# A change to a kernel

A Trainium2 kernel in Tile. Each change is traced through the code before it is run; then its result is given, and at the end why.

## The inputs

From the reference program:

~~~python
D_MODEL = 1024
BATCH = 1
SEQ = 1024
DEPTH = 1
HEAD_DIM = 64
BRANCH_WIDTH = D_MODEL // 2
A_GROUPS = ((128, 1), (512, 4), (2048, 16))
A_HEADS = BRANCH_WIDTH // HEAD_DIM
B_HEADS = BRANCH_WIDTH // HEAD_DIM
B_KV_HEADS = B_HEADS // 4
M_HEADS = 4
M_HEAD_DIM = BRANCH_WIDTH // M_HEADS
N_MEM = 256
GRID_W = 64
ROPE_THETA = 10000.0
Q_BLOCK = 128
NORM_EPS = 1e-6
NEG_INF = -1e30
N_BRANCHES = 3
A_QKV = 3 * len(A_GROUPS) * A_HEADS * HEAD_DIM
B_Q = B_HEADS * HEAD_DIM
B_KV = B_KV_HEADS * HEAD_DIM
M_Q = M_HEADS * M_HEAD_DIM
SPLIT_SIZES = (A_QKV, B_Q, B_KV, B_KV, M_Q, BRANCH_WIDTH, BRANCH_WIDTH, BRANCH_WIDTH, N_BRANCHES * D_MODEL)
IN_WIDTH = A_QKV + B_Q + 2 * B_KV + M_Q + 3 * BRANCH_WIDTH + N_BRANCHES * D_MODEL
kernel_name = 'hybrid_dilated_axial_memory_block'
_drawn_inputs = setup_inputs
def setup_inputs(seed: int = 0) -> dict:
    key = jax.random.key(seed)
    ks = jax.random.split(key, 16)
    nrm = jax.random.normal
    f32 = jnp.float32
    return {
        'x': nrm(ks[0], (BATCH, SEQ, D_MODEL), f32),
        'mem': nrm(ks[1], (BATCH, N_MEM, D_MODEL), f32),
        'g_pre': 1.0 + 0.05 * nrm(ks[2], (DEPTH, D_MODEL), f32),
        'w_in': nrm(ks[3], (DEPTH, D_MODEL, IN_WIDTH), f32) * D_MODEL ** -0.5,
        'b_merge': 0.1 * nrm(ks[4], (DEPTH, N_BRANCHES * D_MODEL), f32),
        'q_norm': 1.0 + 0.05 * nrm(ks[5], (DEPTH, HEAD_DIM), f32),
        'k_norm': 1.0 + 0.05 * nrm(ks[6], (DEPTH, HEAD_DIM), f32),
        'g_mem': 1.0 + 0.05 * nrm(ks[7], (DEPTH, D_MODEL), f32),
        'w_mem_kv': nrm(ks[8], (DEPTH, D_MODEL, 2 * M_Q), f32) * D_MODEL ** -0.5,
        'w_br_a': nrm(ks[9], (DEPTH, BRANCH_WIDTH, D_MODEL), f32) * BRANCH_WIDTH ** -0.5,
        'w_br_b': nrm(ks[10], (DEPTH, BRANCH_WIDTH, D_MODEL), f32) * BRANCH_WIDTH ** -0.5,
        'w_br_m': nrm(ks[11], (DEPTH, BRANCH_WIDTH, D_MODEL), f32) * BRANCH_WIDTH ** -0.5,
        'w_out': nrm(ks[12], (DEPTH, D_MODEL, D_MODEL), f32) * D_MODEL ** -0.5,
        'g_post': 1.0 + 0.05 * nrm(ks[13], (DEPTH, D_MODEL), f32),
    }
def setup_inputs(seed=0):
    import zlib
    import numpy as np
    out = dict(_drawn_inputs(seed))
    spreads = {}
    factors = {'q_norm': 10.486, 'k_norm': 3.782, 'g_mem': 8.0, 'w_br_a': 5.11}
    for name, (base, spread) in spreads.items():
        noise = np.random.default_rng([zlib.crc32(name.encode()), seed]).standard_normal(out[name].shape)
        drawn = base * np.exp(spread * noise) if base else spread * noise
        out[name] = __import__('jax').numpy.asarray(drawn.astype(out[name].dtype))
    for name, factor in factors.items():
        out[name] = (out[name] * factor).astype(out[name].dtype)
    return out
~~~

## The kernel

This version passes the check below. Parts that the changes do not touch are left out, as marked.

~~~python
from contextlib import ExitStack
import numpy as np
import concourse.bass as bass
import concourse.tile as tile
from concourse import mybir
from concourse._compat import with_exitstack
F32 = mybir.dt.float32
R = mybir.dt.float32r
AF = mybir.ActivationFunctionType
OP = mybir.AluOpType
AX = mybir.AxisListType
D = 1024
S = 1024
NT = 8
P = 128
EPS = 1e-6
HD = 64
DIL = (1, 4, 16)
C_ID, C_GP, C_GM, C_BM, C_END = 0, 130, 138, 146, 426
B_COS, B_SIN, B_QN, B_QS, B_KN, B_KS = 0, 512, 170, 234, 298, 362
M_SCALE = 128 ** -0.5
def key_blocks(g):
    if g == 2:
        return [(c, 128) for c in range(0, S, 128)]
    L = S // DIL[g]
    out = []
    for c0 in range(0, S, L):
        out.append((c0, 64))
        out += [(c0 + o, 128) for o in range(64, L - 64, 128)]
        out.append((c0 + L - 64, 64))
    return out
def window(g, T):
    if g == 2:
        return T * 128, T * 128 + 128, 256
    L = S // DIL[g]
    c0 = (T * 128) // L * L
    lo = max(T * 128 - 64, c0)
    hi = min(T * 128 + 192, c0 + L)
    return lo, hi, lo - (T * 128 - 64)
@with_exitstack
def block(ctx: ExitStack, tc: tile.TileContext, x, xT, memT, cst, msk, bcst, tabA, gpost,
          wu, wb, wmem, wbr, wout, out):
    nc = tc.nc
    V, A, G, PE = nc.vector, nc.scalar, nc.gpsimd, nc.tensor
    const = ctx.enter_context(tc.tile_pool(name="const", bufs=1))
    hp = ctx.enter_context(tc.tile_pool(name="hp", bufs=16))
    wp = ctx.enter_context(tc.tile_pool(name="wp", bufs=2))
    ps = ctx.enter_context(tc.tile_pool(name="ps", bufs=1, space=bass.MemoryType.PSUM))
    dram = ctx.enter_context(tc.tile_pool(name="dram", bufs=1, space=bass.MemoryType.DRAM))
    def psd():
        return ps.tile([P, 512], F32, name="d", tag="d", bufs=2)
    bank = {}
    def phase_psum(name, s2=0, s1=0, t=0, o=0):
        assert 2 * s2 + s1 + t + o <= 6
        bank["n"] = (s2, s1, t, o)
        bank["pool"] = tc.tile_pool(name=name, bufs=1, space=bass.MemoryType.PSUM, reuse_waits="tile")
        bank["p"] = bank["pool"].__enter__()
    def end_psum():
        bank["pool"].__exit__(None, None, None)
    def pss():
        return bank["p"].tile([P, 2, 512], F32, name="sc", tag="s2", bufs=bank["n"][0])
    def pss1():
        return bank["p"].tile([P, 512], F32, name="s1", tag="s1", bufs=bank["n"][1])
    def pst():
        return bank["p"].tile([P, 4, 128], F32, name="tr", tag="t", bufs=bank["n"][2])
    def pso():
        return bank["p"].tile([P, 512], F32, name="ov", tag="o", bufs=bank["n"][3])
    phase_psum("ps_m", s1=3, t=2, o=1)
    cs = const.tile([P, C_END], F32, name="cs")
    nc.sync.dma_start(cs, cst)
    ident = cs[:, C_ID:C_ID + 128]
    ones = const.tile([P, 1], F32, name="ones")
    V.memset(ones, 1.0)
    mhalf = const.tile([P, 16], F32, name="mhalf")
    V.memset(mhalf, -0.5)
    rb = const.tile([P, S], F32, name="rb")
    rcol = const.tile([P, NT], F32, name="rcol")
    nrcol = const.tile([P, NT], F32, name="nrcol")
    rsq = const.tile([P, NT], F32, name="rsq")
    hbm = const.tile([P, 24], F32, name="hbm")
    V.tensor_scalar(hbm, cs[:, C_BM:C_BM + 24], 0.5, None, op0=OP.mult)
    def split(dst_h, dst_l, src):
        A.activation(dst_h, src, AF.Copy)
        V.tensor_tensor(dst_l, src, dst_h.bitcast(F32), op=OP.subtract)
    extra = []
    def load_w(src, n=1024):
        if extra:
            extra.append(extra.pop(0))
        raw = (extra[0] if extra else wp).tile([P, 1024], F32, name="wr", bufs=WR)
        nc.sync.dma_start(raw[:, :n], src)
        wh = wp.tile([P, 1024], R, name="wh")
        wl = wp.tile([P, 1024], R, name="wl")
        split(wh[:, :n], wl[:, :n], raw[:, :n])
        k = n // 128
        return (wh[:, :n].rearrange("p (k f) -> p k f", k=k),
                wl[:, :n].rearrange("p (k f) -> p k f", k=k))
    def passes(out_ps, terms):
        n = len(terms)
        for i, (a, b) in enumerate(terms):
            PE.matmul(out_ps, a, b, start=i == 0, stop=i == n - 1)
    def rstd_of(dst, ssq, n, post=None):
        G.tensor_scalar(dst, ssq, 1.0 / n, EPS, op0=OP.mult, op1=OP.add)
        w = dst.shape[-1]
        G.tensor_tensor(dst, dst, mhalf[:, :w], op=OP.pow)
        if post is not None:
            G.tensor_scalar(dst, dst, post, None, op0=OP.mult)
    ctx.enter_context(tc.manual_schedule(engines={mybir.EngineType.PE}))
    hh = [hp.tile([P, S], R, name=f"hh{k}", tag="big") for k in range(8)]
    hl = [hp.tile([P, S], R, name=f"hl{k}", tag="big") for k in range(8)]
    def dense(w, half, dst):
        wh, wl = w
        t = slice(half * 512, half * 512 + 512)
        for k in range(8):
            PE.matmul(dst, wh[:, k, :], hh[k][:, t], start=k == 0, stop=False)
            yield 216
            PE.matmul(dst, wh[:, k, :], hl[k][:, t], start=False, stop=False)
            yield 216
            PE.matmul(dst, wl[:, k, :], hh[k][:, t], start=False, stop=k == 7)
            yield 216
# ... lines 120 to 122 left out
    def prepare(n):
        if n == len(queue) and n in early and n not in ready:
            ready[n] = early[n]()
        if n < len(queue) and n not in ready:
            ready[n] = queue[n][0]()
    done = [0]
    def run_items(count):
        for _ in range(count):
            n = done[0]
            prepare(n)
            prepare(n + 1)
            yield from queue[n][1](ready.pop(n))
            done[0] += 1
    def cost_items(count):
        return sum(q[2] for q in queue[done[0]:done[0] + count])
    def weave(count, att=None, att_cost=0.0, lead=1.0, prio=ATT_PRIO):
# ... lines 139 to 142 left out
        while live_d or live_a:
            if live_d and (not live_a or a / att_cost >= min(1.0, d / dc * lead)):
                try:
                    d += next(dg)
# ... lines 147 to 155 left out
    UNIT = 48 * 216.0
    def add_unit(src, evac):
        def gen(w):
            for half in range(2):
                p = psd()
                yield from dense(w, half, p)
                evac(half, p)
        queue.append((lambda: load_w(src), gen, UNIT))
    fp = {}
    thd = dram.tile([24, P, S], F32, name="thd")
    spilled = set()
    def add_filler(j):
        spilled.add(j)
        def evac(half, p):
            th = fp["p"].tile([P, 512], F32, name="fth", bufs=2)
            V.tensor_tensor(th, p, rb[:, half * 512:half * 512 + 512], op=OP.mult)
            A.activation(th, th, AF.Tanh, scale=0.5, bias=hbm[:, j:j + 1])
            nc.sync.dma_start(thd[j, :, half * 512:half * 512 + 512], th)
        add_unit(wu[U_M + j], evac)
    def add_gate(i, p_):
        def evac(half, p):
            th = fp["p"].tile([P, 512], F32, name="fth", bufs=2)
            V.tensor_tensor(th, p, rb[:, half * 512:half * 512 + 512], op=OP.mult)
            A.activation(p, th, AF.Tanh, scale=0.5)
            V.scalar_tensor_tensor(th, p, 1.0, th, op0=OP.add, op1=OP.mult)
            nc.sync.dma_start(g2d[i, p_, :, half * 512:half * 512 + 512], th)
        add_unit(wu[U_G + 4 * i + p_], evac)
    g2d = dram.tile([3, 4, P, S], F32, name="g2d")
    od = dram.tile([3, 4, P, S], F32, name="od")
    lbd = dram.tile([8, S], F32, name="lbd")
    rld = dram.tile([8, S], F32, name="rld")
    std = dram.tile([4, 2, 3, 2, S], F32, name="std")
    wgd = dram.tile([4, 2, 3, S], F32, name="wgd")
    tsd = dram.tile([4, 4, P, 2, 512], F32, name="tsd")
    def pool(name, side="left"):
        p = tc.tile_pool(name=name, bufs=1, side=side, reuse_waits="tile")
        return p, p.__enter__()
    def close(p):
        p.__exit__(None, None, None)
# ... lines 195 to 198 left out
    KS = kvl.tile([P, 2, S], R, name="KS")
    VS = kvl.tile([P, NT, 2, 64], F32, name="VS")
    kmh = ml.tile([P, 4, 256], R, name="kmh")
    kml = ml.tile([P, 4, 256], R, name="kml")
    vmh = ml.tile([P, 2, 4, 128], R, name="vmh")
    vml = ml.tile([P, 2, 4, 128], R, name="vml")
    xk = [st.tile([P, S], F32, name=f"xk{k}") for k in range(8)]
    acc = st.tile([P, S], F32, name="acc")
    def cols_of(col, acc, n):
        p = pst()
        for T in range(n):
            PE.transpose(p[:, T, :], acc[:, T * 128:T * 128 + 128], ident)
        V.tensor_reduce(col, p[:, :n], axis=AX.X, op=OP.add)
    def rows_of(col, n):
        p = pst()
        for T in range(n):
            PE.transpose(p[:, T, :], col[:, T:T + 1].to_broadcast([P, 128]), ident)
        return p[:, :n].rearrange("p a b -> p (a b)")
    def x_tile(k):
        g = cs[:, C_GP + k:C_GP + k + 1]
        for e in range(2):
            t = slice(e * 512, e * 512 + 512)
            A.activation(hh[k][:, t], xk[k][:, t], AF.Copy, scale=g)
            V.scalar_tensor_tensor(hl[k][:, t], xk[k][:, t], g, hh[k][:, t].bitcast(F32), op0=OP.mult, op1=OP.subtract)
    def x_sq(k):
        if k == 0:
            A.activation(acc, xk[k], AF.Square)
        else:
            A.activation(xk[k], xk[k], AF.Square)
            V.tensor_tensor(acc, acc, xk[k], op=OP.add)
    def fetch_wb(c0):
        raws = []
        for i in range(2):
            raw = wp.tile([P, 1024], F32, name="wr", bufs=WR)
            raws.append(raw.rearrange("p (k f) -> p k f", k=4))
        return raws, mb.tile([P, 8, 256], R, name="wbh"), mb.tile([P, 8, 256], R, name="wbl")
    def load_wb(c0):
        raws, th, tl = fetch_wb(c0)
        for i in range(2):
            nc.sync.dma_start(raws[i], wb[:, 4 * i:4 * i + 4, c0:c0 + 256])
            split(th[:, 4 * i:4 * i + 4], tl[:, 4 * i:4 * i + 4], raws[i])
        return th, tl
    def proj_tok(w, T, dst):
        th, tl = w
        t = slice(T * 128, T * 128 + 128)
        for k in range(8):
            PE.matmul(dst, hh[k][:, t], th[:, k], start=k == 0, stop=False)
            yield 109
            PE.matmul(dst, hl[k][:, t], th[:, k], start=False, stop=False)
            yield 109
            PE.matmul(dst, hh[k][:, t], tl[:, k], start=False, stop=k == 7)
            yield 109
    def qk_norm_rope(p, nh, T, Ct, St, post, dst):
        w = nh * 64
        t1 = mb.tile([P, 256], F32, name="t1b", bufs=2)
        t2 = mb.tile([P, 256], F32, name="t2b", bufs=2)
        A.activation(t2[:, :w], p[:, :w], AF.Square)
        ss = mb.tile([P, 4], F32, name="ssb", bufs=2)
# ... lines 257 to 270 left out
    def k_norm(p, T):
# ... lines 272 to 274 left out
        ss = st.tile([P, 2, 2], F32, name="kss", bufs=4)
# ... lines 276 to 287 left out
    def kv_out(n, kn):
        tp = pst()
        for t in range(2):
            PE.transpose(tp[:, t, :], kn[:, t].rearrange("p a b -> p (a b)"), ident)
        kd = KS[:, :, n * 256:n * 256 + 256]
        for kv in range(2):
            src = tp[kv * 64:kv * 64 + 64, 0:2, :].rearrange("p t q -> p (t q)")
            A.activation(kd[0:64, kv], src, AF.Copy)
            if kv:
                A.activation(kd[64:128, kv], src, AF.Copy)
            V.tensor_tensor(kd[64:128, kv], src, kd[kv * 64:kv * 64 + 64, kv].bitcast(F32), op=OP.subtract)
    def kv_proj():
        banks = [pss1(), pss1(), pss1(), pso()]
        th, tl = wkv
        for k in range(8):
            if k == 7:
                rstd_cols()
            for T in range(NT):
                dst = banks[T // 2][:, T % 2 * 256:T % 2 * 256 + 256]
                t = slice(T * 128, T * 128 + 128)
                for i, (a, b) in enumerate([(hh[k][:, t], th[:, k]), (hl[k][:, t], th[:, k]), (hh[k][:, t], tl[:, k])]):
                    PE.matmul(dst, a, b, start=k == 0 and T % 2 == 0 and i == 0, stop=k == 7 and T % 2 == 1 and i == 2)
        return banks
    def rstd_cols():
        for i in range(2):
            cols_of(rcol[:, 4 * i:4 * i + 4], acc[:, i * 512:i * 512 + 512], 4)
        rstd_of(rcol, rcol, D)
        G.tensor_tensor(rsq, rcol, rcol, op=OP.mult)
        G.tensor_scalar(rsq, rsq, 1.0 / HD, None, op0=OP.mult)
        fp["rstd"] = G.tensor_scalar(nrcol, rcol, -1.0, None, op0=OP.mult)
    mh, mlo, mm, part, kns = [], [], [], [], []
    def mem_prep(c):
        if c == 0:
            mm.extend(st.tile([P, 256], F32, name=f"macc{i}") for i in range(2))
        mh.append(st.tile([P, 4, 256], R, name=f"mh{c}", tag=f"xk{2 + c}"))
        mlo.append(st.tile([P, 4, 256], R, name=f"ml{c}", tag=f"xk{4 + c}"))
# ... lines 324 to 332 left out
    def kn_mult(n):
        t1, ss = part[n]
        kn = st.tile([P, 2, 2, 64], F32, name="kn", bufs=4)
        kns.append(kn)
        V.tensor_tensor(kn, t1, ss[:, :, :, None].to_broadcast([P, 2, 2, 64]), op=OP.mult)
        for t in range(2):
            T = 2 * n + t
            vv = banks[n].rearrange("q (t h d) -> q t h d", t=2, h=4)[:, t, 2:4]
            r = rcol[:, T:T + 1]
            A.activation(VS[:, T], vv, AF.Copy, scale=r)
    def kv_gen(banks):
        def src(n):
            return banks[n].rearrange("q (t h d) -> q t h d", t=2, h=4)[:, :, 0:2], 2 * n
        for i in range(2):
            kt.append(st.tile([P, 4, 2, 2, 64], F32, name=f"kt{i}", tag=f"xk{6 + i}"))
# ... lines 348 to 358 left out
    def b_q(c, w):
        for T in range(NT):
            p = psd() if T % 2 else pss1()
            yield from proj_tok(w, T, p[:, 0:256])
            qk_norm_rope(p, 4, T, tabs["Cq"], tabs["Sq"], -0.125, QN[T][:, 4 * c:4 * c + 4])
    PROJ = 8 * 24 * 109.0
    raws, *wkv = fetch_wb(512)
    def load_wkv(i):
        nc.sync.dma_start(raws[i // 2][:, i % 2 * 2:i % 2 * 2 + 2], wb[:, 2 * i:2 * i + 2, 512:768])
    def split_wkv(i):
        split(wkv[0][:, 2 * i:2 * i + 2], wkv[1][:, 2 * i:2 * i + 2], raws[i // 2][:, i % 2 * 2:i % 2 * 2 + 2])
# ... lines 370 to 375 left out
    bt = st.tile([P, 1024], F32, name="bt")
    nc.sync.dma_start(bt, bcst)
    ET = mybir.EngineType
# ... lines 379 to 381 left out
    for nm in ("Ck", "Sk", "Cq", "Sq"):
        tabs[nm] = (st if nm[1] == "k" else mb).tile([P, NT, 64], F32, name=nm)
    def table(nm, src, gv, E):
        E.tensor_tensor(tabs[nm], bt[:, src:src + 512].rearrange("p (t d) -> p t d", t=NT),
                        cs[:, gv:gv + 64][:, None, :].to_broadcast([P, NT, 64]), op=OP.mult)
# ... lines 387 to 401 left out
    for c in range(2):
        t = st.tile([P, 4, 256], F32, name=f"mt{c}", tag=f"xk{c}")
# ... lines 404 to 414 left out
    def mem_norm_a():
        mm.append(st.tile([P, 2], F32, name="col"))
        cols_of(mm[2], mm[0], 2)
        with tc.high_priority(offset=200):
            rstd_of(mm[2], mm[2], D)
    def mem_norm_b():
        mm.append(st.tile([P, 256], F32, name="mbc"))
        V.tensor_copy(mm[3], rows_of(mm[2], 2))
    def kv_prep(u):
        raw = wp.tile([P, 1024], F32, name="wr", bufs=WR)
        nc.sync.dma_start(raw, wmem[u])
        wh = wp.tile([P, 1024], R, name="wh")
        wl = wp.tile([P, 1024], R, name="wl")
        A.activation(wh, raw, AF.Copy)
        V.tensor_tensor(wl, raw, wh.bitcast(F32), op=OP.subtract)
        return wh.rearrange("p (k f) -> p k f", k=8), wl.rearrange("p (k f) -> p k f", k=8)
    def kv_evac(u, p):
        t = st.tile([P, 256], F32, name="kvt", bufs=2)
        V.scalar_tensor_tensor(t, p[:, 0:256], -M_SCALE if u < 4 else 1.0, mm[3], op0=OP.mult, op1=OP.mult)
        if u < 4:
            split(kmh[:, u], kml[:, u], t)
        else:
            def tail():
                tp = pst()
                for j in range(2):
                    PE.transpose(tp[:, j, :], t[:, j * 128:j * 128 + 128], ident)
                split(vmh[:, :, u - 4, :], vml[:, :, u - 4, :], tp[:, 0:2, :])
            late.append(tail)
    def add_kv(u):
        def gen(w):
            wh, wl = w
            p = psd()
            for k in range(8):
                if u == 0 and k == MN_A:
                    mem_norm_a()
                if u == 0 and k == MN_B:
                    mem_norm_b()
                for i, (a, b) in enumerate([(wh[:, k, :], mh[k // 4][:, k % 4]), (wh[:, k, :], mlo[k // 4][:, k % 4]), (wl[:, k, :], mh[k // 4][:, k % 4])]):
                    PE.matmul(p[:, 0:256], a, b, start=k == 0 and i == 0, stop=k == 7 and i == 2)
                    yield 109
                if u and k == KV_K and late:
                    late.pop()()
            kv_evac(u, p)
        queue.append((lambda: kv_prep(u), gen, 24 * 109.0))
    MQ = {}
    def mq_unit(h):
        def evac(half, p):
            if half == 0:
                MQ[h] = (mt_.tile([P, S], R, name="mqh", bufs=1), mt_.tile([P, S], R, name="mql", bufs=1))
            qh, ql = MQ[h]
            t = slice(half * 512, half * 512 + 512)
            split(qh[:, t], ql[:, t], p)
            if late:
                late.pop()()
        add_unit(wu[U_MQ + h], evac)
    for u in range(8):
        add_kv(u)
    mq_unit(0)
    weave(8)
    close(startp)
    qp, ql_ = pool("qn")
    QN = [ql_.tile([P, 8, 64], F32, name=f"qn{T}") for T in range(NT)]
    mtp, mt_ = pool("mt")
    fp["p"] = mt_
    def m_att(h):
        qh, ql = MQ[h]
        for _ in range(4):
            yield 250
        st = {}
        def scores(n):
            sv = pss1().rearrange("p (t k) -> p t k", t=2)
            nm = mt_.tile([P, 2], F32, name="mnm", bufs=3)
            l = mt_.tile([P, 2], F32, name="mls", bufs=3)
            pm = mt_.tile([P, 2, 256], F32, name="pm", bufs=2)
            for j in range(2):
                t = slice((2 * n + j) * 128, (2 * n + j) * 128 + 128)
                passes(sv[:, j], [(qh[:, t], kmh[:, h]), (qh[:, t], kml[:, h]), (ql[:, t], kmh[:, h])])
            V.tensor_reduce(nm, sv, axis=AX.X, op=OP.min)
            V.tensor_tensor(nm, nm, rcol[:, 2 * n:2 * n + 2], op=OP.mult)
            for j in range(2):
                A.activation(pm[:, j], sv[:, j], AF.Exp, scale=nrcol[:, 2 * n + j:2 * n + j + 1], bias=nm[:, j:j + 1],
                             accum_out=l[:, j:j + 1])
            rl = mt_.tile([P, 2], F32, name="mrl", bufs=4)
            V.reciprocal(rl, l)
            for j in range(2):
                V.tensor_scalar(pm[:, j], pm[:, j], rl[:, j:j + 1], None, op0=OP.mult)
            st[n] = pm
        def trans(n):
            pm = st[n]
            tp = pst().rearrange("p (k t) q -> p k t q", k=2)
            for kt in range(2):
                for j in range(2):
                    PE.transpose(tp[:, kt, j, :], pm[:, j, kt * 128:kt * 128 + 128], ident)
            ph = mt_.tile([P, 2, 256], R, name="mph", bufs=2)
            pl = mt_.tile([P, 2, 256], R, name="mpl", bufs=2)
            split(ph, pl, tp.rearrange("p k t q -> p k (t q)"))
            st[n] = (ph, pl)
        def pv(n):
            ph, pl = st.pop(n)
            o = pso()
            terms = []
            for kt in range(2):
                terms += [(vmh[:, kt, h], ph[:, kt]), (vmh[:, kt, h], pl[:, kt]), (vml[:, kt, h], ph[:, kt])]
            passes(o[:, 0:256], terms)
            om = mt_.tile([P, 256], F32, name="om", bufs=2)
            A.activation(om, o[:, 0:256], AF.Copy)
            nc.sync.dma_start(od[2, h, :, n * 256:n * 256 + 256], om)
        for n in range(7):
            if n < 4:
                scores(n)
            yield 654
            if 0 <= n - 2 < 4:
                trans(n - 2)
            yield 436
            if 0 <= n - 3 < 4:
                pv(n - 3)
            yield 654
    M_COST = 1000.0 + 7 * (654 * 2 + 436.0)
    queue.append((lambda: load_wb(0), lambda w: b_q(0, w), PROJ))
    mq_unit(1)
    queue.append((lambda: load_wb(256), lambda w: b_q(1, w), PROJ))
    mq_unit(2)
    mq_unit(3)
    add_gate(2, 2)
    early[len(queue)] = lambda: load_w(wu[U_G + 11])
    weave(1)
    weave(2, m_att(0), M_COST, 1.2)
    weave(2, m_att(1), M_COST, 1.2)
    weave(1, m_att(2), M_COST, 1.0)
    weave(1, m_att(3), M_COST, 1.0)
    close(mtp)
    close(mbp)
    close(mlp)
    end_psum()
    phase_psum("ps_b", s1=2, t=3, o=1)
    with tc.tile_pool(name="ba", bufs=1, reuse_waits="tile") as ba:
        fp["p"] = ba
        QQ = {}
        def q_prep(T):
            if T:
                QQ[T] = (ba.tile([P, 8, 128], R, name="QH", bufs=2), ba.tile([P, 8, 128], R, name="QL", bufs=2))
            QH, QL = [v.rearrange("p (j e) q -> p e j q", e=2) for v in QQ[T]]
            tp = pst()
            for j in range(4):
                PE.transpose(tp[:, j, :], QN[T][:, 2 * j:2 * j + 2].rearrange("p a b -> p (a b)"), ident)
            for e in range(2):
                a, b = slice(e * 64, e * 64 + 64), slice(64 - e * 64, 128 - e * 64)
                A.activation(QH[a, e], tp[a], AF.Copy)
                A.activation(QH[b, e], tp[a], AF.Copy)
            for e in range(2):
                a = slice(e * 64, e * 64 + 64)
                V.tensor_tensor(QL[0:64, e], tp[a], QH[a, e].bitcast(F32), op=OP.subtract)
        KB = ba.tile([P, 2, S], R, name="KB")
        QQ[0] = (ba.tile([P, 8, 128], R, name="QH", bufs=2), ba.tile([P, 8, 128], R, name="QL", bufs=2))
        lh = ba.tile([P, 512], R, name="blh")
        ll = ba.tile([P, 512], R, name="bll")
        lsum = [ba.tile([P, 512], F32, name=f"bl{i}") for i in range(2)]
        one = ba.tile([P, 1], R, name="one")
        nmt = [ba.tile([P, 68], F32, name=f"bnm{i}") for i in range(2)]
        def b_const():
            G.tensor_scalar(KB[64:68], ones[64:68, :, None].to_broadcast([4, 2, S]), -1.0, None, op0=OP.mult)
            G.tensor_copy(KB[0:64], KS[0:64].bitcast(F32))
            G.tensor_copy(one, ones)
            for t in nmt:
                V.memset(t, 0.0)
        half = [slice(0, 512), slice(512, 1024)]
        def token_block(k):
            tb = [ba.tile([P, 512], F32, name=f"tb{j}", bufs=1) for j in range(4)]
            def whole(dst, i, e):
                return lambda: V.tensor_tensor(dst, hh[i][:, half[e]].bitcast(F32), hl[i][:, half[e]].bitcast(F32), op=OP.add)
            def sub(dst, x, y):
                return lambda: V.tensor_tensor(dst, x, y, op=OP.subtract)
            def store(j, src):
                def fn():
                    h = ba.tile([P, 512], R, name="tbh", bufs=2)
                    l = ba.tile([P, 512], R, name="tbl", bufs=2)
                    split(h, l, src)
                    for x, part in enumerate((h, l)):
                        nc.sync.dma_start(tsd[j, k, :, x], part.bitcast(F32))
                return fn
            b11, b12, b22, b21 = tb
            return [whole(b12, k, 1), whole(b11, k, 0), sub(b11, b12, b11), store(0, b11),
                    whole(b22, k + 4, 1), sub(b12, b22, b12), store(2, b12),
                    sub(b22, b22, b11), store(1, b22), whole(b21, k + 4, 0), sub(b21, b21, b22), store(3, b21)]
        def b_att():
            st = {}
            blocks = []
            def row_max(i, x):
                T, kv = divmod(i, 2)
                j, c = divmod(x, 2)
                if x == 0:
                    st[i] = dict(n=ba.tile([P, 4, 2], F32, name="bn2", bufs=2))
                QH, _ = QQ[T]
                s = pst().rearrange("p a b -> p (a b)")
                PE.matmul(s, QH[:, kv * 4 + j], KS[:, kv, c * 512:c * 512 + 512], start=True, stop=True)
                fp["last"] = V.tensor_reduce(st[i]["n"][:, j, c:c + 1], s, axis=AX.X, op=OP.min)
                if x == 7:
                    V.tensor_tensor(nmt[i % 2][:, 64:68], st[i]["n"][:, :, 0], st[i]["n"][:, :, 1], op=OP.min)
            def shift(i):
                T, kv = divmod(i, 2)
                tp = pst()
                PE.transpose(tp[0:68, 0, :], nmt[i % 2], ident)
                V.tensor_tensor(QQ[T][1][64:68, 4 * kv:4 * kv + 4], tp[64:68, 0:1, :].to_broadcast([4, 4, 128]),
                                ident[64:68, 64:68, None].to_broadcast([4, 4, 128]), op=OP.mult)
            def scores(i, kt):
                T, kv = divmod(i, 2)
                d = st[i]
                QH, QL = QQ[T]
                s = pss1()
                t, h = slice(kt * 128, kt * 128 + 128), slice(4 * kv, 4 * kv + 4)
                PE.matmul(s, KS[:, kv, t], QH[:, h], start=True, stop=False)
                PE.matmul(s, KB[0:68, kv, t], QL[0:68, h], start=False, stop=True)
                pp = ba.tile([P, 512], F32, name="bp", bufs=BP)
                A.activation(pp, s, AF.Exp, scale=-1.0)
                if kt == 1:
                    G.tensor_tensor(lsum[i % 2], d[0], pp, op=OP.add)
                elif kt > 1:
                    G.tensor_tensor(lsum[i % 2], lsum[i % 2], pp, op=OP.add)
                d[kt] = pp
            def pv(i):
                T, kv = divmod(i, 2)
                d = st[i]
                o = pso()
                for kt in range(NT):
                    e = kt % 2
                    PE.matmul(o[e * 64:e * 64 + 64], VS[:, kt, kv], d.pop(kt), start=kt < 2, stop=kt >= NT - 2)
                d["ob"] = ba.tile([64, 512], F32, name="obt", bufs=2)
                A.activation(d["ob"], o[64:128], AF.Copy)
                V.tensor_tensor(d["ob"], d["ob"], o[0:64], op=OP.add)
                split(lh, ll, lsum[i % 2])
            def final(i):
                T, kv = divmod(i, 2)
                d = st.pop(i)
                lt = pst().rearrange("p a b -> p (a b)")[0:1]
                passes(lt, [(one, x) for x in (lh, ll)])
                lr = ba.tile([1, 512], F32, name="blr", bufs=2)
                A.activation(lr, lt, AF.Copy)
                nc.sync.dma_start(lbd[4 * kv:4 * kv + 4, T * 128:T * 128 + 128], lr.rearrange("p (j q) -> p j q", j=4))
                ob = d["ob"]
                for j in range(4):
                    h = kv * 4 + j
                    nc.sync.dma_start(od[1, h // 2, (h % 2) * 64:(h % 2) * 64 + 64, T * 128:T * 128 + 128],
                                      ob[:, j * 128:j * 128 + 128])
            b_const()
            q_prep(0)
            yield 436
            for _ in range(6):
                yield 300
            for n in range(128 + LAG_F + 8):
                if n < 128:
                    i, x = divmod(n, 8)
                    row_max(i, x)
                    if n in (16, 40, 64, 88):
                        blocks += token_block((n - 16) // 24)
                    if blocks and 2 <= x <= 6:
                        with tc.issue_after(fp["last"].ins):
                            blocks.pop(0)()
                    yield 216
                    if i % 2 and i < 15 and x == 4:
                        q_prep((i + 1) // 2)
                        yield 436
                else:
                    yield END_PAD
                if n % 8 == LAG_S % 8 and 0 <= n - LAG_S < 128:
                    shift((n - LAG_S) // 8)
                    yield 109
                m = n - LAG_T
                if m < 0:
                    yield START_PAD
                elif m < 128:
                    scores(*divmod(m, 8))
                    yield 432
                m = n - LAG_P
                if 0 <= m < 128 and m % 8 == 7:
                    pv(m // 8)
                    yield 8 * 432
                m = n - LAG_F
                if m >= 0 and m % 8 == 7 and m < 128:
                    final(m // 8)
                    yield 432
        B_COST = 128 * 1080.0 + 16 * (218 + 432 + 109) + 1800 + LAG_T * START_PAD + (LAG_F + 8) * END_PAD
        ng = 0
        for i in (2, 1, 0):
            for p_ in range(4):
                if (i, p_) not in ((2, 0), (2, 1), (2, 2)) + GATES_A:
                    add_gate(i, p_)
                    ng += 1
        for j in FILL_B:
            add_filler(j)
            ng += 1
        early[len(queue)] = lambda: load_w(wu[2])
        weave(ng, b_att(), B_COST, B_LEAD, B_PRIO)
        rl = ba.tile([P, 64], F32, name="rl")
        nc.sync.dma_start(rl, lbd.rearrange("h (a b) -> (h a) b", b=64))
        V.reciprocal(rl, rl)
        nc.sync.dma_start(rld.rearrange("h (a b) -> (h a) b", b=64), rl)
    close(qp)
    close(kvp)
    end_psum()
    phase_psum("ps_a", s1=4, t=2)
    pss1()
    cbp, cb = pool("cb", "right")
    abp, ab = pool("ab")
    with tc.tile_pool(name="aa", bufs=1, reuse_waits="tile") as aa:
        fp["p"] = aa
        mask = aa.tile([P, 384], F32, name="mask")
        nc.sync.dma_start(mask, msk)
        tab = aa.tile([P, 2, S], F32, name="tab")
        nc.sync.dma_start(tab, tabA)
        vd = aa.tile([P, 2, 4, 2, 64], F32, name="vda")
        G.memset(vd, 0.0)
        V.tensor_tensor(tab[:, 0], tab[:, 0], rb, op=OP.mult)
        G.tensor_tensor(tab[:, 1], tab[:, 1], rb, op=OP.mult)
        def half_of(ap, half, g):
            if g == 0:
                return ap[:, half * 512:half * 512 + 512]
            n = S // DIL[g] // 2
            return ap.rearrange("p (r u) -> p r u", r=DIL[g])[:, :, half * n:half * n + n]
        def classes(ap, g):
            return ap if g == 0 else ap.rearrange("p (u r) -> p r u", r=DIL[g])
        OPS = {}
        def rope_half(o, half, p, scale, g):
            t = slice(half * 512, half * 512 + 512)
            t1 = ab.tile([P, 512], F32, name="t1a", bufs=3)
            t2 = ab.tile([P, 512], F32, name="t2a", bufs=3)
            cos, sin = tab[:, 0, t], tab[:, 1, t]
            def mult(out, x, y):
                if scale is None:
                    return V.tensor_tensor(out, x, y, op=OP.mult)
                return V.scalar_tensor_tensor(out, x, scale, y, op0=OP.mult, op1=OP.mult)
            for a in range(4):
                i, j = slice(32 * a, 32 * a + 32), slice(32 * (a ^ 1), 32 * (a ^ 1) + 32)
                mult(t2[i], p[j], sin[j])
            fp["last"] = mult(t1, p, cos)
            G.tensor_tensor(half_of(o, half, g), classes(t1, g), classes(t2, g), op=OP.add)
        def add_a(p_, g):
            base = (p_ * 3 + g) * 3
            d = OPS[p_, g] = {}
            def qk_evac(name, scale):
                def evac(half, p):
                    if half == 0:
                        d[name] = ab.tile([P, S], F32, name=f"a{name}", bufs=2)
                    rope_half(d[name], half, p, scale, g)
                return evac
            def v_evac(half, p):
                if half == 0:
                    d["vt"] = aa.tile([P, S], F32, name="vta", bufs=1)
                vt = d["vt"]
                n = S // DIL[g]
                rv = rb[:, half * 512:half * 512 + 512]
                if g == 0:
                    dst = vt[:, half * 512:half * 512 + 512]
                else:
                    r = DIL[g]
                    dst = vt.rearrange("p (r u) -> p r u", r=r)[:, :, half * (n // 2):(half + 1) * (n // 2)]
                    p, rv = [v.rearrange("p (u r) -> p r u", r=r) for v in (p, rv)]
                fp["last"] = V.tensor_tensor(dst, p, rv, op=OP.mult)
                if half == 1 and g < 2:
                    for h in range(2):
                        hs = slice(h * 64, h * 64 + 64)
                        for e in range(2):
                            src = vt[hs].rearrange("p (r u) -> p r u", r=DIL[g])[:, :, e * (n - 64):e * (n - 64) + 64]
                            G.tensor_copy(vd[hs, e, :DIL[g], h], src)
            units = [(base, qk_evac("q", -0.125)), (base + 1, qk_evac("k", None)), (base + 2, v_evac)]
            for u, evac in units if base else units[::-1]:
                add_unit(wu[u], evac)
        def item(p_, g):
            blocks = key_blocks(g)
            d, st, raws = {}, {}, {}
            full = [i for i, b in enumerate(blocks) if b[1] == 128]
            part = [i for i, b in enumerate(blocks) if b[1] == 64]
            order = full + part
            pos = {b: i for i, b in enumerate(order)}
            def values(i0):
                if i0 == 0:
                    d["vs"] = aa.tile([P, 12, 2, 64], F32, name="avs", bufs=1)
                vs, vt = d["vs"], d["ops"]["vt"]
                grp = order[i0:i0 + 4]
                tp = pst()
                for j, b in enumerate(grp):
                    c, m = blocks[b]
                    if m == 128:
                        src = vt[:, c:c + m]
                    else:
                        src = vd[:, int(c % (S // DIL[g]) > 0), c // (S // DIL[g])].rearrange("p z u -> p (z u)")
                    PE.transpose(tp[:, j, :], src, ident)
                n = len(grp)
                A.activation(vs[:, i0:i0 + n].rearrange("p b h d -> p b (h d)"), tp[:, :n], AF.Copy)
            def blocks_of(T):
                lo, hi, _ = window(g, T)
                return [(i, c - lo, m) for i, (c, m) in enumerate(blocks) if lo <= c < hi]
            def scores(b):
                if b == 0:
                    d["ops"] = OPS.pop((p_, g))
                    d["lx"] = aa.tile([P, 2, NT], F32, name="lxa", bufs=2)
                    d["sts"] = cb.tile([P, 2, 2, NT], F32, name="sts", bufs=2)
                qa, ka = d["ops"]["q"], d["ops"]["k"]
                for j in range(4):
                    T = 4 * b + j
                    lo, hi, _ = window(g, T)
                    n = hi - lo
                    if j % 2 == 0:
                        banks = [pss1(), pss1()]
                    raws[T] = [x[:, j % 2 * 256:j % 2 * 256 + n] for x in banks]
                    for h in range(2):
                        hs = slice(h * 64, h * 64 + 64)
                        PE.matmul(raws[T][h], qa[hs, T * 128:T * 128 + 128], ka[hs, lo:hi], start=True, stop=True)
            def soft(T):
                lo, hi, mo = window(g, T)
                n = hi - lo
                sts, lx, sv = d["sts"], d["lx"], raws.pop(T)
                pr = aa.tile([P, 576], F32, name="pra", bufs=5)
                for h in range(2):
                    src = pr[:, h * n:h * n + n]
                    bias = sts[:, h, 0, T:T + 1]
                    moved = n == 192 and (h == 0) == (blocks_of(T)[0][2] == 64)
                    raw = pr[:, 384:576] if moved else src
                    fp["last"] = V.tensor_tensor_reduce(raw, sv[h], mask[:, mo:mo + n], 1.0, 3.0e38, OP.add, OP.min, bias)
                    if moved:
                        a, c = (64, 0) if h == 0 else (0, 128)
                        A.activation(src[:, h * 64:h * 64 + 128], raw[:, a:a + 128], AF.Exp, scale=-1.0, bias=bias,
                                     accum_out=sts[:, h, 1, T:T + 1])
                        A.activation(src[:, 128 - h * 128:192 - h * 128], raw[:, c:c + 64], AF.Exp, scale=-1.0,
                                     bias=bias, accum_out=lx[:, h, T:T + 1])
                    else:
                        A.activation(src, raw, AF.Exp, scale=-1.0, bias=bias, accum_out=sts[:, h, 1, T:T + 1])
                st[T] = pr
            def trans(T):
                lo, hi, mo = window(g, T)
                n = hi - lo
                pr = st[T]
                kb = blocks_of(T)
                tp = pst()
                pp = aa.tile([P, 4, 128], F32, name="app", bufs=6)
                terms = [[], []]
                def add(slot, h, i):
                    terms[h].append((pos[i], h, pp[:, slot]))
                if n == 192:
                    f, e = [[b[0] for b in kb if b[2] == m][0] for m in (128, 64)]
                    for slot, c in enumerate((0, 256, 128)):
                        PE.transpose(tp[:, slot, :], pr[:, c:c + 128], ident)
                    for h in range(2):
                        add(h, h, f)
                        add(2, h, e)
                    k = 3
                else:
                    k = 0
                    for i, c, m in kb:
                        for h in range(2):
                            PE.transpose(tp[:, k, :], pr[:, h * n + c:h * n + c + 128], ident)
                            add(k, h, i)
                            k += 1
                A.activation(pp[:, :k], tp[:, :k], AF.Copy)
                st[T] = terms
            def pv(b):
                if b == 0:
                    d["og"] = OG[p_, g] = cb.tile([P, S], F32, name="og", bufs=4)
# ... lines 872 to 888 left out
            def stats():
# ... lines 890 to 898 left out
                sr = cb.tile([32, 128], F32, name="sr", bufs=1)
# ... lines 900 to 927 left out
        def joined(*pieces):
            pieces = [x for x in pieces if x]
            return (lambda: [fn() for fn, _ in pieces]), sum(c for _, c in pieces)
        def plan(it, pre, nxt):
            out = []
            def combining(T):
                if todo and T == STEP_T[-len(todo)]:
                    with tc.issue_after(fp["last"].ins):
                        todo.pop(0)()
            def ready():
                if pre and pre["key"][1] == 2:
                    todo.extend(combine(pre["key"][0], [OG.pop((pre["key"][0], x)) for x in range(3)]))
            if it and not pre:
                out.append(it["scores"][0])
            for T in range(NT if it else 4):
                if T == 2 and pre:
                    out += [(lambda: None, 300.0), pre["stats"]]
                if it and 4 <= T < 4 + len(it["values"]):
                    out += [(lambda: None, 300.0), it["values"][T - 4]]
                if it:
# ... lines 948 to 954 left out
                if T == 3:
                    out.append(joined(pre and pre["pv"][1], it and it["scores"][1]))
                    if pre and it:
                        out.append((ready, 0.0))
                if T == 7:
                    out.append(joined(it["pv"][0], nxt and nxt["scores"][0]))
            return out
        def run(pieces):
            for fn, cost in pieces:
                yield cost
                fn()
        OG = {}
        def combine(p_, ogs):
            c = {}
            wgt = [None] * 3
            def load(g):
                wgt[g] = (ab if p_ < 3 else cb).tile([P, S], F32, name="wgt", bufs=3 if p_ < 3 else 1)
                for h in range(2):
                    nc.sync.dma_start(wgt[g][h * 64:h * 64 + 64], wgd[p_, h, g:g + 1].to_broadcast([64, S]))
            def fetch():
                c["t"] = cb.tile([P, 3, 2, 16], F32, name="cpt", bufs=1)
                for h in range(2):
                    nc.sync.dma_start(c["t"][h * 64:h * 64 + 64], std[p_, h].rearrange("g s (i e) -> i g s e", e=16))
            def weights():
                cpt = c["t"]
                mn = cb.tile([P, 16], F32, name="cmn", bufs=2)
                V.tensor_tensor(mn, cpt[:, 0, 0], cpt[:, 1, 0], op=OP.min)
                V.tensor_tensor(mn, mn, cpt[:, 2, 0], op=OP.min)
                eg = cb.tile([P, 3, 16], F32, name="ceg", bufs=1)
                V.tensor_tensor(eg, cpt[:, :, 0], mn[:, None, :].to_broadcast([P, 3, 16]), op=OP.subtract)
                A.activation(eg, eg, AF.Exp, scale=-1.0)
                dn = cb.tile([P, 3, 16], F32, name="cdn", bufs=1)
                V.tensor_tensor(dn, eg, cpt[:, :, 1], op=OP.mult)
                ds_ = cb.tile([P, 16], F32, name="cds", bufs=2)
# ... lines 989 to 996 left out
            def weigh(g):
                wv = wgt[g].rearrange("p (b a) -> p a b", b=16)
                ogv = ogs[g].rearrange("p (a b) -> p a b", b=16)
                V.tensor_tensor(ogv, ogv, wv, op=OP.mult)
                if g < 2 and p_ == 3:
                    load(g + 1)
                if g:
                    G.tensor_tensor(ogs[0], ogs[0], ogs[g], op=OP.add)
                if g == 2:
                    nc.sync.dma_start(od[0, p_], ogs[0])
# ... lines 1007 to 1009 left out
        BL = {n: {} for n in range(len(pairs))}
        def load_pair(n, u):
            BL[n][u] = wp.tile([P, 1024], F32, name="wr", bufs=WR)
            nc.sync.dma_start(BL[n][u], wu[U_M + pairs[n][u]])
        def own_blocks(n):
            wh = wp.tile([P, 1024], R, name="wh")
            wl = wp.tile([P, 1024], R, name="wl")
            split(wh, wl, BL[n][0])
            for j in range(2):
                BL[n][("A11", "A12")[j]] = wh[:, half[j]], wl[:, half[j]]
        half = [slice(0, 512), slice(512, 1024)]
        def first_blocks():
            load_pair(0, 0)
            load_pair(0, 1)
            own_blocks(0)
        TB, WHOLE = {}, {}
        def token_tiles(nm, tiles):
            for t in tiles:
                k = len(TB.setdefault(nm, []))
                WHOLE[nm, k] = t
                TB[nm].append([t[:, half[x]] for x in range(2)])
        def load_block(nm, ks=None):
            for k in ks or range(len(TB[nm])):
                src = tsd[int(nm[1]) - 1, k]
                if (nm, k) in WHOLE:
                    nc.sync.dma_start(WHOLE[nm, k].bitcast(F32), src.rearrange("p x t -> p (x t)"))
                else:
                    for x in range(2):
                        nc.sync.dma_start(TB[nm][k][x].bitcast(F32), src[:, x])
        todo = []
        STEP_T = (4, 6, 0, 2, 5)
# ... lines 1041 to 1045 left out
        for n in range(len(seq)):
# ... lines 1047 to 1053 left out
            if last:
                token_tiles("T2", [ab.tile([P, S], R, name="wgt", bufs=3) for k in range(3)])
                spare = [ab.tile([P, 512], R, name=f"t{j}a", bufs=3) for j in (1, 2) for k in range(3)]
                TB["T2"].append(spare[0:2])
                TB["T3"] = [spare[2:4], spare[4:6]]
                token_tiles("T3", [ab.tile([P, S], R, name=f"a{c}", bufs=2) for c in "qk"])
# ... lines 1060 to 1072 left out
    SF = [sr.tile([P, 512], F32, name=f"sf{j}") for j in range(4)]
    token_tiles("T1", [ab.tile([P, S], R, name=f"a{c}", bufs=2) for c in "qk"])
    token_tiles("T1", [t1l.tile([P, S], R, name=f"T1{k}") for k in (2, 3)])
# ... lines 1076 to 1079 left out
    PRODUCTS = (("A11", "B11"), ("A12", "B21"), ("S2", "T2"), ("S3", "T3"), ("S4", "B22"), ("S1", "T1"), ("A22", "T4"))
    last = len(pairs) - 1
    def part(n, j):
        return BL[n][j // 2][:, half[j % 2]]
    def weight_sum(n, j):
        u, v, op = {1: (part(n, 2), part(n, 3), OP.add), 2: (SF[0], part(n, 0), OP.subtract),
                    3: (part(n, 0), part(n, 2), OP.subtract), 4: (part(n, 1), SF[1], OP.subtract)}[j]
        G.tensor_tensor(SF[j - 1], u, v, op=op)
    def block_of(n, nm):
        src = part(n, 3) if nm == "A22" else SF[int(nm[1]) - 1]
        t = sr.tile([P, 2, 512], R, name="ch", bufs=5)
        split(t[:, 0], t[:, 1], src)
        BL[n][nm] = t[:, 0], t[:, 1]
    def nth(n, i):
        return PRODUCTS[{4: 6, 5: 4, 6: 5}.get(i, i) if n == last else i]
    def prod(n, i):
        an, bn = nth(n, i)
        dst = pss1()
        ah, al = [v.rearrange("p (k f) -> p k f", k=4) for v in BL[n][an]]
        passes(dst, [t for k in range(4) for t in (
            (ah[:, k], TB[bn][k][0]), (ah[:, k], TB[bn][k][1]), (al[:, k], TB[bn][k][0]))])
        return dst
    p1, v, y, w = [sr.tile([P, 512], F32, name=f"sp{j}") for j in range(4)]
    def add(dst, x, z):
        V.tensor_tensor(dst, x, z, op=OP.add)
    def gate_out(n, u, t, x, z):
        r = sr.tile([P, 512], F32, name="rs", bufs=2)
        j = pairs[n][u]
        add(r, x, z)
        V.tensor_tensor(r, r, rb[:, half[t]], op=OP.mult)
        return lambda: (A.activation(r, r, AF.Tanh, scale=0.5, bias=hbm[:, j:j + 1]),
                        nc.scalar.dma_start(thd[j, :, half[t]], r))
# ... lines 1112 to 1128 left out
    GG = {}
    def g_load(i, k):
        ot = pre["p"].tile([P, S], F32, name="ot", bufs=4)
        nc.sync.dma_start(ot, od[i, k])
        gt = pre["p"].tile([P, S], F32, name="gt", bufs=2)
        nc.sync.dma_start(gt, g2d[i, k])
        GG[i, k] = [ot, gt]
    def r_load(k):
        rt = my.tile([P, S], F32, name="raw", bufs=2)
        for h in range(2):
            nc.sync.dma_start(rt[h * 64:h * 64 + 64], rld[2 * k + h:2 * k + h + 1].to_broadcast([64, S]))
        GG[1, k].append(rt)
    def g_mult(i, k):
        ot, gt = GG[i, k][:2]
        V.scalar_tensor_tensor(ot, ot, 0.5, gt, op0=OP.mult, op1=OP.mult)
        if i == 1:
            V.tensor_tensor(ot, ot, GG[i, k][2], op=OP.mult)
    def g_split(i, k, t):
        b = k + 4 * (i == 1)
        split(hh[b][:, t], hl[b][:, t], GG[i, k][0][:, t])
    YW = {}
    steps = [(n, i, f) for n, i in enumerate((2, 1, 0)) for f in range(8)]
    def y_load(m):
        if m < len(steps):
            _, i, f = steps[m]
            YW[m] = wp.tile([P, 1024], F32, name="wr", bufs=WR)
            nc.sync.dma_start(YW[m][:, 0:512], wbr[i, f])
    def y_split(m):
        if m < len(steps):
            t = wp.tile([P, 1024], R, name="wh")
            split(t[:, 0:512], t[:, 512:1024], YW[m][:, 0:512])
            YW[m] = [t[:, 512 * x:512 * x + 512].rearrange("p (k f) -> p k f", k=4) for x in range(2)]
    pre = {}
    com = combine(3, [OG.pop((3, x)) for x in range(3)])
    COM = {(0, 0): 0, (1, 1): 1, (2, 1): 2, (3, 1): 3, (4, 1): 4}
    def slot(n, i):
        first = n == 0
        if not first and i == 1 and n < last:
            load_pair(n + 1, 1)
        if i == 6 and n + 1 < last:
            load_pair(n + 2, 0)
        todo_ = (("S2",), ("S3", "A22"), ("S4",), ("S1",)) if first else (("A22",), ("S4",), ("S1",))
# ... lines 1171 to 1213 left out
    before = None
# ... lines 1215 to 1232 left out
    wo += [(mg.tile([P, D], R, name=f"woh{k}"), mg.tile([P, D], R, name=f"wol{k}")) for k in range(4, 8)]
    raws, THS = {}, {}
    def th_load(m):
        if m < len(steps):
            _, i, f = steps[m]
            THS[m] = my.tile([P, S], F32, name="th", bufs=3)
            nc.sync.dma_start(THS[m], thd[8 * i + f])
    def wo_load(k):
        raws[k] = my.tile([P, D], F32, name="raw", bufs=2)
        nc.sync.dma_start(raws[k], wout[k])
    def y_unit(m):
        n, i, f = steps[m]
        wh, wl = YW.pop(m)
        s = pss()
        for h in half:
            terms = []
            for k in range(4):
                gh, gl = [x[k + 4 * (i == 1)][:, h] for x in (hh, hl)]
                terms += [(wh[:, k], gh), (wh[:, k], gl), (wl[:, k], gh)]
            passes(s[:, int(h.start > 0)], terms)
        return s
    def y_evac(m, s):
        n, i, f = steps[m]
        sv = s.rearrange("p a b -> p (a b)")
        th = THS.pop(m)
        if n == 0:
            accs[f] = mg.tile([P, S], F32, name=f"acc{f}")
            V.scalar_tensor_tensor(accs[f], th, 1.0, sv, op0=OP.add, op1=OP.mult)
        else:
            V.scalar_tensor_tensor(th, th, 1.0, sv, op0=OP.add, op1=OP.mult)
            G.tensor_tensor(accs[f], accs[f], th, op=OP.add)
# ... lines 1264 to 1266 left out
    for m, (n, i, f) in enumerate(steps):
# ... lines 1268 to 1281 left out
        if n < 2:
            if f - 1 in (0, 1, 3, 5):
                g_mult(j, f // 2)
            if f - 2 in (0, 1, 3, 5):
                g_split(j, (f - 1) // 2, slice(0, S))
        if m >= 15 and m < 23:
            wo_load(m - 15)
        if n == 2:
# ... lines 1290 to 1294 left out
    gp = fo.tile([P, D], F32, name="gp")
    nc.sync.dma_start(gp, gpost)
    prep = pre["pp"]
    for T in range(NT):
        t = slice(T * 128, T * 128 + 128)
        ah = wp.tile([P, 8, 128], R, name="wh")
        al = wp.tile([P, 8, 128], R, name="wl")
# ... lines 1302 to 1320 left out
        xt = fo.tile([P, D], F32, name="xt", bufs=1)
        nc.sync.dma_start(xt, x[t, :])
        res = fo.tile([P, D], F32, name="res", bufs=2)
        ss = fo.tile([P, 4], F32, name="fss", bufs=2)
# ... lines 1325 to 1330 left out
        else:
            sq = fo.tile([P, 512], F32, name="fsq", bufs=1)
# ... lines 1333 to 1348 left out
START_PAD, END_PAD = 700, 300
MN_A, MN_B = 0, 7
KV_K = 5
WR, KV_STEP, RB_WAIT, KN_PAD = 2, 700, 1500, 2800.0
LAG_S, LAG_T, LAG_P, LAG_F = 10, 12, 14, 15
BP = 12
B_LEAD, B_PRIO = 1.0, 120
G_AT = 4
ATT_PRIO = 120
LA_T, LA_P = 2, 3
FILL_B = (16, 17)
GATES_A = ((0, 1), (0, 2), (0, 3))
U_G = 36
U_MQ = 48
U_M = 52
# ... lines 1364 to 1372 left out
    def unit(cols):
        return w[:, cols].reshape(8, P, 128).transpose(1, 0, 2)
# ... lines 1375 to 1408 left out
    def angles(pos, dr):
        half = dr // 2
        inv = np.power(f(10000.0), -np.arange(half, dtype=f) * f(2.0) / f(dr))
        a = pos.astype(f)[:, None] * inv[None, :]
        return np.cos(a), np.sin(a)
# ... lines 1414 to 1435 left out
_ORDER = ['x', 'xT', 'memT', 'cst', 'msk', 'bcst', 'tabA', 'gpost', 'wu', 'wb', 'wmem', 'wbr', 'wout']
def kernel(**inputs):
# ... lines 1438 to 1443 left out
    for n in _ORDER:
        a = np.ascontiguousarray(arr[n])
        arrays[f"in_{n}"] = a
        args.append(nc.dram_tensor(f"in_{n}", a.shape, mybir.dt.from_np(a.dtype), kind="ExternalInput").ap())
    args.append(nc.dram_tensor("out_0", (S, D), F32, kind="ExternalOutput").ap())
# ... lines 1449 to 1453 left out
~~~

## The check

Each version is built for the chip and then run in the instruction-level simulator with its race detector on. The run must end, and the outputs must be finite and agree with the reference within bounds. A version can fail by a data race, a semaphore race, a deadlock, NaN or inf, wrong values, a read of memory that it has not written, or a refusal by the build. The simulator fills memory that was never written with NaN and refuses most reads of bytes that still belong to an earlier tile. Tile gives a tile its slot at its first write; tiles of one tag take their slots in the order in which the code first writes them, while other ready work may be reordered; a deadlock over slots is found when the kernel is built.

## Change 1, to the kernel above

~~~diff
--- before.py
+++ after.py
@@ -664,9 +664,9 @@
                 if n < 128:
                     i, x = divmod(n, 8)
                     row_max(i, x)
-                    if n in (16, 40, 64, 88):
-                        blocks += token_block((n - 16) // 24)
-                    if blocks and 2 <= x <= 6:
+                    if n % 32 == 0:
+                        blocks += token_block(n // 32)
+                    if blocks and x in (0, 1, 3):
                         with tc.issue_after(fp["last"].ins):
                             blocks.pop(0)()
                     yield 216
~~~

### Trace

1. The diff has one hunk, in the main loop of `b_att`.
- `token_block(k)` is now appended at n = 0, 32, 64, 96 with k = n // 32, instead of n = 16, 40, 64, 88.
- One step is popped when x is 0, 1 or 3, instead of 2 to 6.
- It touches the SBUF tiles `tb0` to `tb3` (bufs=1), `tbh` and `tbl` (bufs=2) of pool `ba`, reads of `hh` and `hl`, the DRAM tile `tsd`, and the ordering edge on `fp["last"]`. No shape or PSUM bank changes.

2. Is every k still covered? 0 // 32 = 0, 32 // 32 = 1, 64 // 32 = 2, 96 // 32 = 3. The test sits under `if n < 128`, so n = 128 never gives k = 4. `hh[k + 4]` reaches index 7 at most, and `tsd[j, k, :, x]` stays inside `[4, 4, P, 2, 512]`.

3. How long is a block? The returned list holds `whole(b12)`, `whole(b11)`, `sub`, `store(0)`, `whole(b22)`, `sub`, `store(2)`, `sub`, `store(1)`, `whole(b21)`, `sub`, `store(3)`. That is 12 steps, 48 in all.

4. Are all steps popped before n reaches 128? There are 3 pops for each group of 8 trips, and 32 trips hold 4 groups, so 12 pops.
- Block 0 is appended at n = 0, before the pop test of the same trip. It pops at n = 0, 1, 3, 8, 9, 11, 16, 17, 19, 24, 25, 27, and the list is then empty.
- Block 1 pops at 32, 33, 35, up to 59. Block 2 pops from 64 to 91.
- Block 3 pops at 96, 97, 99, 104, 105, 107, 112, 113, 115, 120, 121, 123. The last, `store(3, b21)`, falls at 123, below 128.
All 16 pairs (j, k) of `tsd` are written, each for x = 0 and 1, so `load_block`, with `src = tsd[int(nm[1]) - 1, k]`, finds written bytes.

5. Is `fp["last"]` set at n = 0? `row_max(i, x)` runs first in the trip and assigns `fp["last"] = V.tensor_reduce(...)`. The name therefore holds the reduce of the same trip at each pop. The edge runs from an earlier traced VectorE instruction to later ones, in trace order.

6. Can the single slots of `tb0` to `tb3` deadlock? Block k's tiles are first written at their `whole` steps. `tb1` of block 1 is written at n = 32; the last reader of block 0's `b12` is `store(2)` at step 7, n = 16. `tb0` is written at 33, and the last reader of the earlier `b11` is `sub(b22, b22, b11)` at n = 17. `tb2` is written at 41, last read by `sub(b21, b21, b22)` at n = 25. `tb3` is written at 56, last read at n = 27. Every release is traced before the next first write, and the readers are ScalarE and VectorE work that needs only `tbh` and `tbl`.

7. Do `tbh` and `tbl` cycle? Each `store` takes one of each, fills them by `split(h, l, src)` and sends them to `tsd`. A slot is freed by the DMA two stores back, whose data come from its own `split`. The stores of block 0 fall at n = 8, 16, 19, 27. No TensorE instruction of this phase waits for `tbh` or `tbl`, so the manually ordered TensorE stream only sees delay.

8. Are the inputs ready at the earlier start? `whole` reads `hh[i]` and `hl[i]`, which `x_tile` writes. The call of `x_tile` is left out, but `dense` and `proj_tok` read all eight tiles across both halves in the memory phase, before `ps_b`. The overwrite by `g_split` comes in later phases, long after n = 123. Inside a block the order is unchanged, so each `sub` reads a tile written by an earlier step, for example `sub(b11, b12, b11)` at n = 3 after the writes at 0 and 1.

9. New neighbours on VectorE. At x = 0, 1, 3 the neighbours include the reduce from PSUM into `bn2` and the evacuations of the woven gates. At n % 8 = 2, `shift` writes `QQ[T][1][64:68]`, reading one PSUM input and `ident[64:68]`. The Trainium skill, in "VectorE: DVE Perf Modes", ties the hang to a first instruction whose two SBUF inputs start in different quadrants. `whole` and `sub` take both inputs from partition 0, and `shift` has only one SBUF input. The other printed VectorE operations of this phase with PSUM sources also have a single SBUF input, except the full-partition ones starting at 0. `A.activation(dst_h, src, AF.Copy)` stays SBUF to SBUF on ScalarE.

10. Space. The tags and bufs are the same; `tb0` to `tb3`, `tbh` and `tbl` are only first used 16 trips earlier, within the same open pool `ba`. The body of `weave` is partly left out; the yields are unchanged by the diff.

11. The forecast is a pass. The riskiest point is the exact fit of 48 steps into 48 pops, since a lost final `store(3, b21)` would leave `tsd[3, 3]` unwritten. The line `if blocks and x in (0, 1, 3):` closes it, giving the twelfth pop of block 3 at n = 123. Slot reuse and operand order hold by steps 6 to 8.

Verdict before the run: it passes the check (chance of passing: 92 in 100).

### Result

The version passed the check. It also gave the right result on a Trainium2 chip.

## Why change 1 passed

A near version produced NaN or inf:

~~~text
NonfiniteError: tsd_109 has 65536 nan elements, 100%
~~~

From that version to this one:

~~~diff
--- before.py
+++ after.py
@@ -665,6 +665,6 @@
                     i, x = divmod(n, 8)
                     row_max(i, x)
-                    if n in (8, 36, 64, 92):
-                        blocks += token_block((n - 8) // 28)
+                    if n % 32 == 0:
+                        blocks += token_block(n // 32)
                     if blocks and x in (0, 1, 3):
                         with tc.issue_after(fp["last"].ins):
~~~

The rule comes from the code: `token_block` returns 12 steps, steps are popped only under `if n < 128`, and nothing drains `blocks` afterwards, so every step must be popped inside those trips. With `x in (0, 1, 3)` there are 16 × 3 = 48 pops for 4 × 12 = 48 steps, with none to spare. The line `if n % 32 == 0:` keeps the fit: each block starts on a pop trip with an empty list, and `store(3, b21)` of block 3 runs at n = 123.

The near version appends at `n in (8, 36, 64, 92)`, so the pops at n = 0, 1, 3 find an empty list and 45 remain. Blocks 0, 1 and 2 end at n = 35, 67 and 99. Block 3 gets 9 pops, from 104 to 123, ending with `store(1, b22)`. Its `whole(b21, k + 4, 0)`, last `sub` and `store(3, b21)` are never traced, and `tsd[3, 3]` stays unwritten.

The message reports `tsd_109` with 65536 NaN elements, 100%. That is 128 × 512, one x half of a `tsd` entry, likely the read `src[:, x]` in `load_block`; the message does not name the reader. The near version on a chip: not run.

The trace in hindsight. Step 4 decided it: 12 steps a block, 12 pops in 32 trips, the last pop at n = 123. Step 11 named the lost `store(3, b21)` and an unwritten `tsd[3, 3]` as the risk, which matches the near version's message. Step 10 is false in its count: only the first `token_block` call moves 16 trips earlier. The first writes move by 18 trips for `tb1` (18 to 0) and `tb0` (19 to 1), by 13 for `tb2` (22 to 9) and for `tbh` and `tbl` (21 to 8), and by 6 for `tb3` (30 to 24). This does not bear on the result. Step 8 rested on the left-out call of `x_tile`, step 10 on the partly left-out `weave`, and step 4 did not see the calls of `load_block`. The pass settles the slot reuse of steps 6 and 7 and the early reads of step 8; the right result on the chip agrees with step 9 for that run.

To carry over. When a change moves the trips at which deferred steps are appended to or popped from a list inside a bounded loop, count the pop trips from the first append to the loop's end against the number of steps, and check that the last store is reached.
